# A change to a kernel

A Trainium2 kernel in Tile for eight cores. Each change is traced through the code before it is run; then its result is given, and at the end why.

## The inputs

From the reference program:

~~~python
D_MODEL = 1024
BATCH = 1
SEQ = 2048
DEPTH = 1
GRID_W = 64
CTX_LEN = 256
SSD_HEAD_DIM = 64
D_SSD = D_MODEL
SSD_HEADS = D_SSD // SSD_HEAD_DIM
D_STATE = 128
D_CONV = 5
CHUNK = 128
D_POOL = D_MODEL
POOL_WINDOWS = (2, 4, 8, 16)
N_POOL_GROUPS = len(POOL_WINDOWS)
POOL_GROUP_DIM = D_POOL // N_POOL_GROUPS
D_MIX = D_SSD + D_POOL
D_XBC = D_SSD + 2 * D_STATE
D_IN_PROJ = D_SSD + D_XBC + 2 * SSD_HEADS + D_POOL
D_FF = ((8 * D_MODEL // 3 + 255) // 256) * 256
DEEPNORM_ALPHA = (2 * DEPTH) ** 0.25
DEEPNORM_BETA = (8 * DEPTH) ** -0.25
LN_EPS = 1e-5
kernel_name = 'hybrid_ssd_pool_deepnorm_dit_block'
_first_inputs = setup_float32
_narrow_inputs = setup_float32
~~~

The reference program's inputs, by name, type and shape, before any split over the cores:

~~~text
x: bfloat16 [1, 2048, 1024]
c: bfloat16 [1, 1024]
ctx: bfloat16 [1, 256, 1024]
c_ctx: bfloat16 [1024]
emb_ln_g: bfloat16 [1024]
emb_ln_b: bfloat16 [1024]
w_ada: bfloat16 [1, 1024, 6144]
b_ada: bfloat16 [1, 6144]
in_proj: bfloat16 [1, 1024, 3360]
conv_w: bfloat16 [1, 5, 1280]
conv_b: bfloat16 [1, 1280]
dt_bias: bfloat16 [1, 2, 16]
a_log: bfloat16 [1, 2, 16]
d_skip: bfloat16 [1, 16]
ssd_norm_g: bfloat16 [1, 1024]
pool_w: bfloat16 [1, 4, 256, 256]
pool_scale: bfloat16 [1, 1024]
w_out: bfloat16 [1, 2048, 1024]
ln1_g: bfloat16 [1, 1024]
ln1_b: bfloat16 [1, 1024]
w_gate: bfloat16 [1, 1024, 2816]
w_up: bfloat16 [1, 1024, 2816]
w_down: bfloat16 [1, 2816, 1024]
ln2_g: bfloat16 [1, 1024]
ln2_b: bfloat16 [1, 1024]
~~~

## The kernel

This version passes the check below.

~~~python
import contextlib
import numpy as np
import ml_dtypes
import concourse.bass as bass
import concourse.tile as tile
from concourse import mybir
from concourse.kernels.custom_comms.mesh import tile_mesh_allgather_device, tile_mesh_alltoall_device
BF = mybir.dt.bfloat16
F32 = mybir.dt.float32
ACT = mybir.ActivationFunctionType
ALU = mybir.AluOpType
G8 = [list(range(8))]
ALPHA = 2.0 ** 0.25
EPS = 1e-5
AX = ("core_a", "core_b", "hbm")
ENG = mybir.EngineType
def input_shard_spec():
    return {
        "w_ada": (None, None, AX),
        "b_ada": (None, AX),
    }
def _consts():
    k = np.arange(128)[:, None]
    j = np.arange(128)[None, :]
    ident = (k == j)
    cb = np.concatenate([ident, k <= j, k >= j, k > j, k < j, np.ones((128, 128))], axis=1)
    cb = cb.astype(ml_dtypes.bfloat16)
    rows, cols = 32, 64
    ftab = np.zeros((8, 128, 32 + 64 + 4 + 16), np.float32)
    band = np.zeros((8, 128, 9, 128), np.float32)
    for r in range(8):
        h = (2, 4, 8, 16)[r // 2] // 2
        nr = np.minimum(np.arange(rows) + h, rows) - np.maximum(np.arange(rows) - h, 0)
        nq = np.minimum(np.arange(cols) + h, cols) - np.maximum(np.arange(cols) - h, 0)
        ftab[r, :, 0:32] = 1.0 / nr
        ftab[r, :, 32:96] = 1.0 / nq
        ftab[r, :, 96:98] = 0.0 if r == 0 else 1.0
        ftab[r, :, 98:100] = 0.0 if r == 7 else 1.0
        ftab[r, :, 100:116] = -(nr[:, None] * nq[None, :]).reshape(16, 128).T
        for e in range(9):
            dr = (k // 64) - (2 * (e - 4) + j // 64)
            dc = (k % 64) - (j % 64)
            band[r, :, e, :] = (dr >= -h) & (dr < h) & (dc >= -h) & (dc < h)
    band = band.reshape(8, 128, 1152).astype(ml_dtypes.bfloat16)
    return cb, ftab, band
class Sub:
    def __init__(self, pool, name, lo, hi, bufs=1):
        self.pool, self.name, self.off, self.hi, self.bufs, self.at = pool, name, lo, hi, bufs, {}
    def tile(self, shape, dt, name, tag=None):
        key = tag or name
        if key not in self.at:
            n = 4 if dt == F32 else 2
            for d in shape[1:]:
                n *= d
            self.at[key] = self.off
            self.off += self.bufs * ((n + 31) // 32 * 32)
            assert self.off <= self.hi, (self.name, name, self.off, self.hi)
        return self.pool.tile(shape, dt, name=name, tag=self.name + "_" + key, bufs=self.bufs, offset=self.at[key])
def kernel(tc, ins, outs):
    with tc.block(schedule_with_timeline_sim=True):
        _body(tc, ins, outs)
def _body(tc, ins, outs):
    nc = tc.nc
    out = outs[0]
    V, S, P, T, D = nc.vector, nc.scalar, nc.gpsimd, nc.tensor, nc.sync
    cb_np, ftab_np, band_np = _consts()
    cb_d = nc.inline_tensor(cb_np, "k_cb")
    ft_d = nc.inline_tensor(ftab_np, "k_ft")
    bd_d = nc.inline_tensor(band_np, "k_bd")
    pid = D.partition_id()
    pidv = V.partition_id()
    def gate(later, earlier):
        tc.add_manual_dep(later.ins, earlier.ins.name,
                          mybir.DependencyInfo(mybir.DependencyClass.Sync, mybir.DependencyReason.DATA), reason="order")
    def nosync(later, earlier):
        tc.add_manual_dep(later.ins, earlier.ins.name,
                          mybir.DependencyInfo(mybir.DependencyClass.NoSync, mybir.DependencyReason.DATA), reason="order")
    st = contextlib.ExitStack()
    with st:
        ar = st.enter_context(tc.sbuf_pool(name="ar", bufs=1))
        ps = st.enter_context(tc.psum_pool(name="ps", bufs=8))
        K = 1024
        O_WG = 23 * K
        O_S1 = O_WG + 8 * K
        O_S1R = O_S1 + 42 * K
        O_L1 = O_S1R + K
        O_L1R = O_L1 + 60 * K
        O_PL = O_L1R + 8 * K
        O_IG = O_PL + 22 * K + 512
        TOP = O_IG + 43 * K
        per = Sub(ar, "per", 0, O_WG)
        wgp = Sub(ar, "wgp", O_WG, O_S1)
        s1p = Sub(ar, "s1", O_S1, O_S1R)
        s1r = Sub(ar, "s1r", O_S1R, O_L1, 2)
        e1p = Sub(ar, "e1", O_L1, O_PL)
        l1p = Sub(ar, "l1", O_L1, O_L1R)
        l1r = Sub(ar, "l1r", O_L1R, O_PL, 2)
        plp = Sub(ar, "pl", O_PL, O_IG)
        l1x = Sub(ar, "l1x", O_L1, O_L1 + 9 * K)
        igp = Sub(ar, "ig", O_IG, TOP)
        wop = Sub(ar, "wop", TOP - 32 * K, TOP)
        s2a = Sub(ar, "s2a", O_PL, TOP - 32 * K - 5 * K)
        s2b = Sub(ar, "s2b", TOP - 32 * K - 5 * K, TOP - 32 * K, 2)
        wg2 = Sub(ar, "wg2", O_S1 + 44 * K, O_S1 + 76 * K, 4)
        s2r = Sub(ar, "s2r", O_S1 + 76 * K, O_S1 + 82 * K, 2)
        s2q = Sub(ar, "s2q", O_S1 + 82 * K, O_PL)
        s2p = Sub(ar, "s2", O_S1, O_S1 + 44 * K)
        def psum(dt=F32, tag="pt"):
            n = 512 if dt == F32 else 1024
            return ps.tile([128, n], dt, name=tag, tag=tag, bufs=2 if tag == "fl" else 3)
        rows1 = e1p.tile([128, 128], BF, name="rows1")
        rows2 = e1p.tile([128, 128], BF, name="rows2")
        cb = per.tile([128, 768], BF, name="cb")
        xt = e1p.tile([128, 2, 1024], BF, name="xt")
        D.dma_start(out=rows1[0:8, :], in_=ins["c"][0, :].rearrange("(k p) -> k p", p=128))
        S.dma_start(out=rows1[8:16, :], in_=ins["c_ctx"][:].rearrange("(k p) -> k p", p=128))
        S.dma_start(out=rows1[32:38, :], in_=ins["b_ada"][0].rearrange("(k p) -> k p", p=128))
        S.dma_start(out=rows1[16:24, :], in_=ins["emb_ln_g"][:].rearrange("(k p) -> k p", p=128))
        S.dma_start(out=rows1[24:32, :], in_=ins["emb_ln_b"][:].rearrange("(k p) -> k p", p=128))
        D.dma_start(out=cb[:], in_=cb_d[:, :])
        wada = e1p.tile([128, 8, 768], BF, name="wada")
        wv = ins["w_ada"][0].rearrange("(k p) n -> p k n", p=128)
        xv = ins["x"][0, bass.ds(pid * 256, 256), :].rearrange("(t p) d -> p t d", p=128)
        D.dma_start(out=wada[:, :, 0:384], in_=wv[:, :, 0:384])
        D.dma_start(out=xt[:, 0, :], in_=xv[:, 0, :])
        D.dma_start(out=wada[:, :, 384:768], in_=wv[:, :, 384:768])
        D.dma_start(out=xt[:, 1, :], in_=xv[:, 1, :])
        xh = e1p.tile([4, 1024], BF, name="xh")
        D.dma_start(out=xh[0:2, :], in_=ins["x"][0, bass.ds((pid * 256 + 2046) % 2048, 2), :])
        D.dma_start(out=xh[2:4, :], in_=ins["x"][0, bass.ds((pid * 256 + 256) % 2048, 2), :])
        ipv = ins["in_proj"][0].rearrange("(k p) n -> p k n", p=128)
        NW = 3 * 128 + 256 + 32
        wr = e1p.tile([128, 8, NW], BF, name="wr")
        cx = e1p.tile([128, 2, 1024], BF, name="cx")
        D.dma_start(out=wr[:, :, 384:672], in_=ipv[:, :, 2048:2336])
        P.dma_start(out=rows2[0:8, :], in_=ins["ln1_g"][0].rearrange("(k p) -> k p", p=128))
        P.dma_start(out=rows2[8:16, :], in_=ins["ln1_b"][0].rearrange("(k p) -> k p", p=128))
        P.dma_start(out=rows2[16:24, :], in_=ins["ssd_norm_g"][0].rearrange("(k p) -> k p", p=128))
        P.dma_start(out=rows2[24:32, :], in_=ins["pool_scale"][0].rearrange("(k p) -> k p", p=128))
        cwv = ins["conv_w"][0]
        P.dma_start(out=rows2[32:42, :], in_=cwv[:, 1024:1280].rearrange("k (b p) -> k b p", p=128))
        P.dma_start(out=rows2[42:44, :], in_=ins["conv_b"][0, 1024:1280].rearrange("(b p) -> b p", p=128))
        D.dma_start(out=rows2[44:49, :], in_=cwv[:, bass.ds(pid * 128, 128)])
        D.dma_start(out=rows2[49:50, :], in_=ins["conv_b"][0:1, bass.ds(pid * 128, 128)])
        ftab = s1p.tile([128, 116], F32, name="ftab")
        D.dma_start(out=ftab[:], in_=ft_d[bass.ds(pid, 1), :, :].rearrange("o p f -> p (o f)"))
        dtb = s1p.tile([128, 32], BF, name="dtb")
        P.dma_start(out=dtb[:], in_=ins["dt_bias"][:, :, :].rearrange("o d h -> o (d h)").to_broadcast([128, 32]))
        D.dma_start(out=cx[:], in_=ins["ctx"][0].rearrange("(t p) d -> p t d", p=128))
        alog = s1p.tile([128, 2, 2], BF, name="alog")
        dsk = s1p.tile([128, 1], BF, name="dsk")
        late = []
        late.append(D.dma_start(out=wr[:, :, 0:128], in_=ipv[:, :, bass.ds(pid * 128 + 1024, 128)]))
        late.append(D.dma_start(out=wr[:, :, 256:384], in_=ipv[:, :, bass.ds(pid * 128 + 2336, 128)]))
        late.append(D.dma_start(out=wr[:, :, 128:256], in_=ipv[:, :, bass.ds(pid * 128, 128)]))
        for d_ in range(2):
            late.append(D.dma_start(out=alog[:, d_, :], in_=ins["a_log"][0, d_:d_ + 1, bass.ds(pid * 2, 2)].to_broadcast([128, 2])))
        for h in range(2):
            late.append(D.dma_start(out=dsk[64 * h:64 * h + 64, :], in_=ins["d_skip"][0:1, bass.ds(pid * 2 + h, 1)].to_broadcast([64, 1])))
        ident = cb[:, 0:128]
        Uin = cb[:, 128:256]
        Lin = cb[:, 256:384]
        Mgt = cb[:, 384:512]
        Mlt = cb[:, 512:640]
        ones = cb[:, 640:768]
        eps2 = per.tile([128, 2], F32, name="eps2")
        V.memset(eps2[:, 0:1], EPS)
        V.memset(eps2[:, 1:2], -0.5)
        pt = psum(BF)
        T.transpose(pt[:, 0:38], rows1[0:38, :], ident[0:38, 0:38])
        colv = per.tile([128, 88], F32, name="colv")
        V.tensor_copy(colv[:, 0:38], pt[:, 0:38])
        embg, embb = colv[:, 16:24], colv[:, 24:32]
        sig = e1p.tile([128, 16], F32, name="sig")
        S.activation(sig[:], colv[:, 0:16], ACT.Exp, scale=-1.0)
        V.tensor_scalar(out=sig[:], in0=sig[:], scalar1=1.0, scalar2=None, op0=ALU.add)
        V.reciprocal(sig[:], sig[:])
        silc = e1p.tile([128, 2, 8], BF, name="silc")
        V.tensor_tensor(silc[:].rearrange("p a b -> p (a b)"), colv[:, 0:16], sig[:], op=ALU.mult)
        pt = psum()
        for b in range(6):
            for k in range(8):
                T.matmul(pt[:, 2 * b:2 * b + 2], wada[:, k, b * 128:(b + 1) * 128], silc[:, :, k], start=(k == 0), stop=(k == 7))
        modo = e1p.tile([128, 6, 2], F32, name="modo")
        mo_i = V.tensor_tensor(modo[:], pt[:, 0:12].rearrange("p (a b) -> p a b", b=2),
                               colv[:, 32:38].unsqueeze(2).broadcast_to([128, 6, 2]), op=ALU.add)
        mods = per.tile([128, 8, 12], F32, name="mods")
        tile_mesh_allgather_device(tc, mods[:], modo[:].rearrange("p a b -> p (a b)"), "R p f -> S p R f", replica_groups=G8, stream="m")
        def rstd(dst, var, np_):
            V.tensor_scalar(out=dst, in0=var, scalar1=EPS, scalar2=None, op0=ALU.add)
            P.tensor_tensor(dst, dst, eps2[0:np_, 1:2], op=ALU.pow)
        def ln_stats(x_ap, np_, mv, pool, nm):
            stt = pool.tile([128, 2, 6], F32, name="st_" + nm, tag="lnst")
            V.bn_stats(stt[0:np_, 0, :], x_ap[:, 0:512])
            V.bn_stats(stt[0:np_, 1, :], x_ap[:, 512:1024])
            V.bn_aggr(mv[0:np_, 0:2], stt[0:np_, :, :])
            rstd(mv[0:np_, 2:3], mv[0:np_, 1:2], np_)
        ownh = e1p.tile([128, 8, 4], BF, name="ownh")
        ownc = e1p.tile([128, 2, 8, 128], BF, name="ownc")
        xn = e1p.tile([128, 2, 1024], BF, name="xn")
        xg = igp.tile([128, 2, 8, 8, 128], BF, name="xg")
        for t in range(2):
            mv = s1r.tile([128, 3], F32, name="mv")
            ln_stats(xt[:, t, :], 128, mv, s1r, f"x{t}")
            V.tensor_scalar(out=xn[:, t, :], in0=xt[:, t, :], scalar1=mv[:, 0:1], scalar2=mv[:, 2:3], op0=ALU.subtract, op1=ALU.mult)
            pt = psum(BF)
            for k in range(8):
                T.transpose(pt[:, k * 128:(k + 1) * 128], xn[:, t, k * 128:(k + 1) * 128], ident)
            pv = pt[:].rearrange("p (k t) -> p k t", k=8)
            S.copy(ownc[:, t, 0:4, :], pv[:, 0:4, :])
            own_i = V.tensor_copy(ownc[:, t, 4:8, :], pv[:, 4:8, :])
        for t in range(2):
            tile_mesh_allgather_device(tc, xg[:, t].rearrange("p r k t -> p r (k t)"), ownc[:, t].rearrange("p k t -> p (k t)"), "R p f -> S p R f", replica_groups=G8, stream=f"x{t}")
        for n_, i in enumerate(late):
            gate(i, mo_i if n_ == 0 else own_i)
        m6 = mods[:].rearrange("p r (b c) -> p (r b) c", c=2)
        def mod(j, c):
            return m6[:, 8 * j:8 * j + 8, c]
        pt = psum(BF)
        T.transpose(pt[:, 0:50], rows2[0:50, :], ident[0:50, 0:50])
        V.tensor_copy(colv[:, 38:88], pt[:, 0:50])
        dg = s1p.tile([128, 3, 5, 128], BF, name="dg")
        for k in range(5):
            V.tensor_scalar(out=dg[:, 0, k, :], in0=ident, scalar1=colv[:, 70 + 2 * k:71 + 2 * k], scalar2=None, op0=ALU.mult)
            V.tensor_scalar(out=dg[:, 1, k, :], in0=ident, scalar1=colv[:, 71 + 2 * k:72 + 2 * k], scalar2=None, op0=ALU.mult)
            S.activation(dg[:, 2, k, :], ident, ACT.Copy, scale=colv[:, 82 + k:83 + k])
        mv = s1r.tile([128, 3], F32, name="mv")
        ln_stats(xh[:], 4, mv, s1r, "xh")
        xhn = e1p.tile([4, 1024], BF, name="xhn")
        V.tensor_scalar(out=xhn[:], in0=xh[:], scalar1=mv[0:4, 0:1], scalar2=mv[0:4, 2:3], op0=ALU.subtract, op1=ALU.mult)
        pt = psum(BF, "fl")
        for k in range(8):
            T.transpose(pt[:, k * 4:k * 4 + 4], xhn[:, k * 128:(k + 1) * 128], ident[0:4, 0:4])
        pv = pt[:, 0:32].rearrange("p (k t) -> p k t", k=8)
        V.tensor_copy(ownh[:], pv)
        def modvec(c, nm):
            g = per.tile([128, 8], F32, name="mg" + nm)
            s = per.tile([128, 8], F32, name="ms" + nm)
            V.scalar_tensor_tensor(out=g[:], in0=mod(1, c), scalar=1.0, in1=embg, op0=ALU.add, op1=ALU.mult)
            V.scalar_tensor_tensor(out=s[:], in0=mod(1, c), scalar=1.0, in1=embb, op0=ALU.add, op1=ALU.mult)
            V.tensor_tensor(s[:], s[:], mod(0, c), op=ALU.add)
            return g, s
        gx, sx = modvec(0, "x")
        sxb = e1p.tile([128, 8], BF, name="sxb")
        V.tensor_copy(sxb[:], sx[:])
        wp = igp.tile([128, 8, NW], BF, name="wp")
        for k in range(8):
            V.tensor_scalar(out=wp[:, k, 384:672], in0=wr[:, k, 384:672], scalar1=gx[:, k:k + 1], scalar2=None, op0=ALU.mult)
        bcol = s1p.tile([128, 5], F32, name="bcol")
        def colbias(i, c0, after=None):
            pt = psum(F32, "fl")
            cs = []
            for k in range(8):
                m_i = T.matmul(pt[:, 0:1], wr[:, k, c0:c0 + 128], sxb[:, k:k + 1], start=(k == 0), stop=(k == 7))
                if after is not None:
                    nosync(m_i, after)
                cs.append(m_i)
            V.tensor_copy(bcol[:, i:i + 1], pt[:, 0:1])
            return cs
        colbias(2, 384)
        colbias(3, 512)
        pt = psum()
        for k in range(8):
            T.matmul(pt[0:1, 0:32], sxb[:, k:k + 1], wr[:, k, 640:672], start=(k == 0), stop=(k == 7))
        brow = s1p.tile([1, 32], BF, name="brow")
        V.tensor_copy(brow[:], pt[0:1, 0:32])
        NS = 8 * 128 + 128
        sndt = s1p.tile([128, NS // 2], F32, name="sndt")
        snd = sndt[:].bitcast(BF)
        pre = e1p.tile([128, 2, 260], BF, name="pre")
        emask = ftab[:, 96:100]
        BCt = e1p.tile([128, 2, 256], BF, name="BCt")
        for b in range(2):
            pt = psum(F32, "stp")
            for k in range(8):
                T.matmul(pt[:, 0:256].rearrange("p (a b) -> p a b", a=2), wp[:, k, 384 + 128 * b:512 + 128 * b], ownc[:, :, k, :], start=(k == 0), stop=(k == 7))
            for k in range(8):
                T.matmul(pt[:, 256:260], wp[:, k, 384 + 128 * b:512 + 128 * b], ownh[:, k, :], start=(k == 0), stop=(k == 7))
            S.activation(pre[:, b, 2:258], pt[:, 0:256], ACT.Identity, bias=bcol[:, 2 + b:3 + b])
            V.tensor_scalar(out=pre[:, b, 0:2], in0=pt[:, 256:258], scalar1=bcol[:, 2 + b:3 + b], scalar2=emask[:, 0:1], op0=ALU.add, op1=ALU.mult)
            V.tensor_scalar(out=pre[:, b, 258:260], in0=pt[:, 258:260], scalar1=bcol[:, 2 + b:3 + b], scalar2=emask[:, 2:3], op0=ALU.add, op1=ALU.mult)
        pt = psum()
        for t in range(2):
            for k in range(8):
                T.matmul(pt[:, t * 32:t * 32 + 32], ownc[:, t, k, :], wp[:, k, 640:672], start=(k == 0), stop=False)
            T.matmul(pt[:, t * 32:t * 32 + 32], ones[0:1, :], brow[:, :], start=False, stop=True)
        V.tensor_tensor(sndt[:, 512:576].rearrange("p (a b) -> p a b", a=2), pt[:, 0:64].rearrange("p (a b) -> p a b", a=2),
                        dtb[:].unsqueeze(1).broadcast_to([128, 2, 32]), op=ALU.add)
        for b in range(2):
            pt = psum(F32, "stp")
            for k in range(5):
                T.matmul(pt[:, 0:256], dg[:, b, k, :], pre[:, b, k:k + 256], start=(k == 0), stop=(k == 4))
            S.activation(BCt[:, b, :], pt[:, 0:256], ACT.Silu, bias=colv[:, 80 + b:81 + b])
        V.tensor_copy(snd[:, 0:256], BCt[:, 1, :])
        pt = psum(BF)
        for t in range(2):
            T.transpose(pt[:, t * 128:(t + 1) * 128], BCt[:, 0, t * 128:(t + 1) * 128], ident)
        S.copy(snd[:, 256:512], pt[:, 0:256])
        pt = psum(F32, "stp")
        for t in range(2):
            T.matmul(pt[:, t * 128:(t + 1) * 128], BCt[:, 0, t * 128:(t + 1) * 128], BCt[:, 1, t * 128:(t + 1) * 128], start=True, stop=True)
        sv = snd[:, 512:1024].rearrange("p (c d f) -> p c d f", c=2, d=2)
        for d_ in range(2):
            V.tensor_tensor(sv[:, :, d_, :], pt[:, 0:256].rearrange("p (c f) -> p c f", c=2), (Uin, Lin)[d_].unsqueeze(1).broadcast_to([128, 2, 128]), op=ALU.mult)
        rcvt = s1p.tile([128, 8, NS // 2], F32, name="rcvt")
        rcv = rcvt[:].rearrange("p r f -> p (r f)").bitcast(BF).rearrange("p (r f) -> p r f", r=8)
        tile_mesh_allgather_device(tc, rcvt[:], sndt[:], "R p f -> S p R f", replica_groups=G8, stream="r")
        gc, sc_ = modvec(1, "c")
        cxT = e1p.tile([128, 8, 256], BF, name="cxT")
        for t in range(2):
            mv = s1r.tile([128, 3], F32, name="mv")
            ln_stats(cx[:, t, :], 128, mv, s1r, f"c{t}")
            cx_i = V.tensor_scalar(out=cx[:, t, :], in0=cx[:, t, :], scalar1=mv[:, 0:1], scalar2=mv[:, 2:3], op0=ALU.subtract, op1=ALU.mult)
        for kh in range(2):
            pt = psum(BF, "fl")
            for kk in range(4):
                for t in range(2):
                    T.transpose(pt[:, kk * 256 + t * 128:kk * 256 + t * 128 + 128], cx[:, t, (4 * kh + kk) * 128:(4 * kh + kk + 1) * 128], ident)
            for kk in range(4):
                k = 4 * kh + kk
                S.activation(cxT[:, k, :], pt[:, kk * 256:kk * 256 + 256], ACT.Identity, scale=gc[:, k:k + 1], bias=sc_[:, k:k + 1])
        def wscale(n_, c0):
            for k in range(8):
                V.tensor_scalar(out=wp[:, k, c0:c0 + 128], in0=wr[:, k, c0:c0 + 128], scalar1=gx[:, k:k + 1], scalar2=None, op0=ALU.mult)
            colbias(n_, c0)
        def proj_group(c0, fin, t, g, after=None, tag="fl"):
            pt = psum(F32, tag)
            for k in range(8):
                mm = T.matmul(pt[:].rearrange("p (a b) -> p a b", a=4), wp[:, k, c0:c0 + 128], xg[:, t, 4 * g:4 * g + 4, k, :], start=(k == 0), stop=(k == 7))
                if after is not None:
                    nosync(mm, after)
            return fin(t, g, pt[:].rearrange("p (a b) -> p a b", a=4)), mm
        def proj(c0, fin, after=None, tag="fl"):
            for t in range(2):
                for g in range(2):
                    r_ = proj_group(c0, fin, t, g, after, tag)
            return r_
        wscale(0, 0)
        xsp = s1p.tile([128, 2052], BF, name="xsp")
        P.memset(xsp[:, 0:2], 0.0)
        P.memset(xsp[:, 2050:2052], 0.0)
        xspv = xsp[:, 2:2050].rearrange("p (r t i) -> p t r i", t=2, i=128)
        xs_i, u_m = proj(0, lambda t, g, pv: S.activation(xspv[:, t, 4 * g:4 * g + 4, :], pv, ACT.Identity, bias=bcol[:, 0:1]), tag="stp")
        pt = psum()
        for t in range(2):
            for k in range(8):
                nosync(T.matmul(pt[:, t * 32:t * 32 + 32], cxT[:, k, 128 * t:128 + 128 * t], wr[:, k, 640:672], start=(k == 0), stop=(k == 7)), u_m)
        dtc = s1p.tile([128, 2, 2, 16], F32, name="dtc")
        V.tensor_tensor(dtc[:].rearrange("p a d h -> p a (d h)"), pt[:, 0:64].rearrange("p (a b) -> p a b", a=2), dtb[:].unsqueeze(1).broadcast_to([128, 2, 32]), op=ALU.add)
        xst = s1p.tile([128, 18, 128], BF, name="xst")
        cpre = e1p.tile([128, 2, 260], BF, name="cpre")
        P.memset(cpre[:, :, 0:2], 0.0)
        P.memset(cpre[:, :, 258:260], 0.0)
        ctB = e1p.tile([128, 256], BF, name="ctB")
        for b, (c0, dgi) in enumerate(((0, 2), (384, 0))):
            pt = psum(F32, "fl")
            for k in range(8):
                nosync(T.matmul(pt[:, 0:256], wr[:, k, c0:c0 + 128], cxT[:, k, :], start=(k == 0), stop=(k == 7)), u_m)
            S.copy(cpre[:, b, 2:258], pt[:, 0:256])
            pt = psum(F32, "fl")
            for k in range(5):
                T.matmul(pt[:, 0:256], dg[:, dgi, k, :], cpre[:, b, k:k + 256], start=(k == 0), stop=(k == 4))
            if b == 0:
                S.activation(xst[:, 0:2, :].rearrange("p a b -> p (a b)"), pt[:, 0:256], ACT.Silu, bias=colv[:, 87:88])
            else:
                cb_i = S.activation(ctB[:], pt[:, 0:256], ACT.Silu, bias=colv[:, 80:81])
        cBt = s1p.tile([128, 2, 128], BF, name="cBt")
        pt = psum(BF)
        for t in range(2):
            T.transpose(pt[:, t * 128:(t + 1) * 128], ctB[:, t * 128:(t + 1) * 128], ident)
        S.copy(cBt[:], pt[:, 0:256].rearrange("p (a b) -> p a b", a=2))
        for k in range(8):
            V.tensor_scalar(out=wp[:, k, 256:384], in0=wr[:, k, 256:384], scalar1=gx[:, k:k + 1], scalar2=None, op0=ALU.mult)
        colbias(4, 256)
        wscale(1, 128)
        egb = e1p.tile([128, 2, 1024], BF, name="egb")
        for i, n in enumerate(("emb_ln_g", "emb_ln_b")):
            gate(P.dma_start(out=egb[:, i, :], in_=ins[n][:].unsqueeze(0).to_broadcast([128, 1024])), mo_i)
        nosync(V.tensor_scalar(out=egb[:], in0=egb[:], scalar1=ALPHA, scalar2=None, op0=ALU.mult), cx_i)
        res = per.tile([128, 2, 1024], BF, name="res")
        for t in range(2):
            nosync(V.tensor_tensor(res[:, t, :], xn[:, t, :], egb[:, 0, :], op=ALU.mult), cx_i)
            V.tensor_tensor(res[:, t, :], res[:, t, :], egb[:, 1, :], op=ALU.add)
        cbf = s1p.tile([128, 3, 128], F32, name="cbf")
        P.tensor_copy(cbf[:], cb[:, 384:768].rearrange("p (a b) -> p a b", a=3))
        xsv = xst[:, 2:18, :].rearrange("p (t r) i -> p r t i", t=2)
        for g in range(4):
            pt = psum(F32, "stp")
            for k in range(5):
                T.matmul(pt[:], dg[:, 2, k, :], xsp[:, 512 * g + k:512 * g + k + 512], start=(k == 0), stop=(k == 4))
            cb_i = S.activation(xsv[:, 2 * g:2 * g + 2], pt[:].rearrange("p (r t i) -> p r t i", r=2, t=2), ACT.Silu, bias=colv[:, 87:88])
        xw = l1p.tile([128, 2, 18, 128], BF, name="xw")
        dtr = l1p.tile([128, 2, 18, 2], F32, name="dtr")
        rdt = rcvt[:, :, 512:576].rearrange("p r (c d h) -> p r c d h", c=2, d=2)
        for d_ in range(2):
            V.tensor_copy(dtr[:, d_, 0:2, :], dtc[:, :, d_, bass.ds(pidv * 2, 2)])
            for c in range(2):
                V.tensor_copy(dtr[:, d_, 2 + 8 * c:10 + 8 * c, :], rdt[:, :, c, d_, bass.ds(pidv * 2, 2)])
        ld_i = S.preload_act_table_set("natural_log_exp_and_others")
        nosync(ld_i, cb_i)
        f4 = lambda ap: ap.rearrange("p b c d -> p (b c d)")
        dt = l1p.tile([128, 2, 18, 2], F32, name="dt")
        sp1 = l1p.tile([128, 72], F32, name="sp1")
        sp2 = l1p.tile([128, 72], F32, name="sp2")
        V.tensor_scalar(out=sp1[:], in0=f4(dtr[:]), scalar1=0.0, scalar2=None, op0=ALU.max)
        V.scalar_tensor_tensor(out=sp2[:], in0=sp1[:], scalar=-2.0, in1=f4(dtr[:]), op0=ALU.mult, op1=ALU.add)
        ex_i = S.activation(sp2[:], sp2[:], ACT.Exp)
        nosync(ex_i, ld_i)
        S.activation(sp2[:], sp2[:], ACT.Ln, bias=1.0)
        V.tensor_tensor(f4(dt[:]), sp1[:], sp2[:], op=ALU.add)
        aneg = l1p.tile([128, 2, 2], F32, name="aneg")
        nosync(S.activation(aneg[:], alog[:], ACT.Exp), ld_i)
        al = l1p.tile([128, 2, 18, 2], F32, name="al")
        alb = l1p.tile([128, 2, 18, 2], BF, name="alb")
        for d_ in range(2):
            V.scalar_tensor_tensor(out=al[:, d_, :, :], in0=dt[:, d_, :, :], scalar=-1.0, in1=aneg[:, d_, :].unsqueeze(1).broadcast_to([128, 18, 2]), op0=ALU.mult, op1=ALU.mult)
        alb_i = V.tensor_copy(alb[:], al[:])
        pt = psum()
        af = al[:, 0, :, :].rearrange("p a b -> p (a b)")
        ab = al[:, 1, :, :].rearrange("p a b -> p (a b)")
        gtf, ltf, onf = (cbf[:, i, :] for i in range(3))
        T.matmul(pt[:, 0:36], gtf, af, start=True, stop=True)
        T.matmul(pt[:, 36:72], ltf, ab, start=True, stop=True)
        T.matmul(pt[:, 72:108], onf, af, start=True, stop=True)
        T.matmul(pt[:, 108:144], onf, ab, start=True, stop=True)
        ex = l1p.tile([128, 2, 2, 18, 2], F32, name="ex")
        S.activation(ex[:].rearrange("p a b c d -> p (a b c d)"), pt[:, 0:144], ACT.Exp)
        wnb = l1p.tile([128, 2, 18, 2], BF, name="wnb")
        V.tensor_tensor(f4(wnb[:]), ex[:, 0].rearrange("p b c d -> p (b c d)"), f4(dt[:]), op=ALU.mult)
        xtk = l1p.tile([128, 18, 128], BF, name="xtk")
        assert l1p.at['xw'] == O_L1
        for sl in ((0, 1, 2, 10, 3, 11), (4, 12, 5, 13, 6, 14), (7, 15, 8, 16, 9, 17)):
            pt = psum(BF)
            for q in range(6):
                T.transpose(pt[:, q * 128:(q + 1) * 128], xst[:, sl[q], :], ident)
            pv = pt[:, 0:768].rearrange("p (a b) -> p a b", b=128)
            if sl[0] == 0:
                S.copy(xtk[:, 0:2, :], pv[:, 0:2])
                S.copy(xtk[:, 2:18, :].rearrange("p (t r) i -> p r t i", t=2)[:, 0:2], pv[:, 2:6].rearrange("p (r t) i -> p r t i", t=2))
            else:
                S.copy(xtk[:, 2:18, :].rearrange("p (t r) i -> p r t i", t=2)[:, sl[0] - 2:sl[0] + 1], pv.rearrange("p (r t) i -> p r t i", t=2))
        def weigh(d_, c0, n):
            V.tensor_tensor(xw[:, d_, c0:c0 + n, :].rearrange("p c (h f) -> p (c h) f", f=64),
                            xtk[:, c0:c0 + n, :].rearrange("p c (h f) -> p (c h) f", f=64),
                            wnb[:, d_, c0:c0 + n, :].rearrange("p c h -> p (c h)").unsqueeze(2).broadcast_to([128, 2 * n, 64]), op=ALU.mult)
        for d_, c0, n in ((0, 0, 2), (1, 0, 2), (0, 2, 4), (0, 10, 4), (1, 6, 4), (1, 14, 4), (0, 6, 4), (0, 14, 4), (1, 2, 4), (1, 10, 4)):
            weigh(d_, c0, n)
        hb = l1p.tile([128, 2, 17, 128], BF, name="hb")
        def btok(slot):
            if slot < 2:
                return cBt[:, slot, :]
            t, r = (slot - 2) // 8, (slot - 2) % 8
            return rcv[:, r, 256 + 128 * t:384 + 128 * t]
        xslot = [2 + 8 * (c % 2) + c // 2 for c in range(16)]
        orders = [[0, 1] + xslot, [1, 0] + xslot[::-1]]
        for i in range(17):
            if i % 2 == 0:
                stp = psum(F32, "stp")[:].rearrange("p (a b) -> p a b", a=2)
                for i2 in range(i, min(i + 2, 17)):
                    for d_ in range(2):
                        sl = orders[d_][i2]
                        T.matmul(stp[:, i2 % 2, d_ * 128:(d_ + 1) * 128], btok(sl), xw[:, d_, sl, :], start=True, stop=True)
            pt = stp[:, i % 2, :]
            if i == 0:
                S.copy(hb[:, :, 0, :], pt[:, 0:256].rearrange("p (d f) -> p d f", d=2))
                continue
            for d_ in range(2):
                sl = orders[d_][i]
                for h in range(2):
                    V.scalar_tensor_tensor(out=hb[:, d_, i, h * 64:h * 64 + 64], in0=hb[:, d_, i - 1, h * 64:h * 64 + 64],
                                           scalar=ex[:, 1, d_, sl, h:h + 1],
                                           in1=pt[:, d_ * 128 + h * 64:d_ * 128 + h * 64 + 64], op0=ALU.mult, op1=ALU.add)
        band = plp.tile([128, 1152], BF, name="band")
        gate(D.dma_start(out=band[:], in_=bd_d[bass.ds(pid, 1), :, :].rearrange("o p f -> p (o f)")), u_m)
        norm = plp.tile([128, 2048], BF, name="norm")
        nosync(P.tensor_tensor(norm[:].rearrange("p (r c) -> p r c", c=64), ftab[:, 0:32].unsqueeze(2).broadcast_to([128, 32, 64]),
                               ftab[:, 32:96].unsqueeze(1).broadcast_to([128, 32, 64]), op=ALU.mult), cx_i)
        cnt = plp.tile([128, 16, 128], BF, name="cnt")
        nosync(P.tensor_tensor(cnt[:], ident.unsqueeze(1).broadcast_to([128, 16, 128]), ftab[:, 100:116].unsqueeze(2).broadcast_to([128, 16, 128]), op=ALU.mult), cx_i)
        utok = plp.tile([128, 16, 128], BF, name="utok")
        utv = utok[:].rearrange("p (r t) i -> p t r i", t=2)
        ub = s1p.tile([128, 2048], BF, name="ub")
        for t in range(2):
            for g in range(2):
                uch = l1r.tile([128, 4, 128], BF, name="uch")
                proj_group(256, lambda t, g, pv: S.activation(uch[:], pv, ACT.Identity, bias=bcol[:, 4:5]), t, g)
                pt = psum(BF, "fl")
                for q in range(4):
                    T.transpose(pt[:, q * 128:q * 128 + 128], uch[:, q, :], ident)
                S.copy(utv[:, t, 4 * g:4 * g + 4, :], pt[:, 0:512].rearrange("p (a b) -> p a b", a=4))
        xdt = l1p.tile([128, 2, 18, 128], BF, name="xdt")
        Gm = l1p.tile([128, 2, 4, 2, 2, 2, 128], BF, name="Gm")
        CT2 = [plp.tile([128, 4, 2, 2, 2, 128], BF, name="CT0"), l1x.tile([128, 4, 2, 2, 2, 128], BF, name="CT1")]
        ygs = l1p.tile([128, 2, 8, 128], BF, name="ygs")
        yr = per.tile([128, 2, 8, 128], BF, name="yr")
        def prep(t, k, z_s):
            s0 = 2 + 8 * t + 2 * k
            am = l1r.tile([128, 2, 2, 2, 128], BF, name="am")
            for d_ in range(2):
                V.tensor_tensor(am[:, d_].rearrange("p a b f -> p (a b) f"), (Mgt, Mlt)[d_].unsqueeze(1).broadcast_to([128, 4, 128]),
                                alb[:, d_, s0:s0 + 2, :].rearrange("p c h -> p (c h)").unsqueeze(2).broadcast_to([128, 4, 128]), op=ALU.mult)
            pe = psum()
            for q in range(2):
                for h in range(2):
                    o = pe[:, q * 256 + h * 128:q * 256 + h * 128 + 128]
                    T.matmul(o, am[:, 0, q, h, :], Uin, start=True, stop=False)
                    T.matmul(o, am[:, 1, q, h, :], Lin, start=False, stop=True)
            E_ = l1r.tile([128, 2, 2, 128], BF, name="E_")
            e_i = S.activation(E_[:].rearrange("p a b c -> p (a b c)"), pe[:], ACT.Exp)
            if z_s is not None:
                nosync(e_i, z_s)
            for q in range(2):
                cm = rcv[:, 2 * k + q, 512 + 256 * t:768 + 256 * t].rearrange("p (d f) -> p d f", d=2)
                V.tensor_tensor(Gm[:, t, k, q], E_[:, q].unsqueeze(2).broadcast_to([128, 2, 2, 128]),
                                cm.unsqueeze(1).broadcast_to([128, 2, 2, 128]), op=ALU.mult)
            for q in range(2):
                pe = psum()
                for d_ in range(2):
                    for h in range(2):
                        T.matmul(pe[:, (2 * d_ + h) * 128:(2 * d_ + h) * 128 + 128], alb[:, d_, s0 + q, h:h + 1].broadcast_to([128, 128]), (Uin, Lin)[d_], start=True, stop=True)
                ct = CT2[t][:, k, q].rearrange("p d h f -> p (d h) f")
                e_i = S.activation(ct.rearrange("p a f -> p (a f)"), pe[:], ACT.Exp)
                if z_s is not None:
                    nosync(e_i, z_s)
                CT = rcv[:, 2 * k + q, 128 * t:128 * t + 128]
                (V if t else P).tensor_tensor(ct, ct, CT.unsqueeze(1).broadcast_to([128, 4, 128]), op=ALU.mult)
            return e_i
        def xdtw(d_, s0):
            P.tensor_tensor(xdt[:, d_, s0:s0 + 4, :].rearrange("p c (h f) -> p (c h) f", f=64),
                            xtk[:, s0:s0 + 4, :].rearrange("p c (h f) -> p (c h) f", f=64),
                            dt[:, d_, s0:s0 + 4, :].rearrange("p c h -> p (c h)").unsqueeze(2).broadcast_to([128, 8, 64]), op=ALU.mult)
        def prep_t(t, z_s=None):
            nonlocal_e = None
            for g in range(2):
                for d_ in range(2):
                    xdtw(d_, 2 + 8 * t + 4 * g)
                for k in (2 * g, 2 * g + 1):
                    nonlocal_e = prep(t, k, z_s)
            return nonlocal_e
        def y_t(t, e_i):
            for g in range(2):
                z_s = S.activation(zs[:, t, 4 * g:4 * g + 4, :], zs[:, t, 4 * g:4 * g + 4, :], ACT.Silu)
                nosync(z_s, e_i)
                yp = psum(F32, "stp")
                for q4 in range(4):
                    k, q = 2 * g + q4 // 2, q4 % 2
                    sl = 2 + 8 * t + 4 * g + q4
                    c = 2 * (4 * g + q4) + t
                    yo = yp[:, q4 * 128:(q4 + 1) * 128]
                    for h in range(2):
                        hs = slice(64 * h, 64 * h + 64)
                        for d_ in range(2):
                            T.matmul(yo[hs, :], xdt[:, d_, sl, hs], Gm[:, t, k, q, h, d_, :], start=(d_ == 0 and q4 == 0), stop=False, skip_group_check=True)
                    for h in range(2):
                        hs = slice(64 * h, 64 * h + 64)
                        for d_ in range(2):
                            T.matmul(yo[hs, :], hb[:, d_, (c + 1, 16 - c)[d_], hs], CT2[t][:, k, q, d_, h, :], start=False, stop=(d_ == 1), skip_group_check=True)
                yv = ygs[:, t, 4 * g:4 * g + 4, :].rearrange("p a b -> p (a b)")
                V.scalar_tensor_tensor(out=yv, in0=xst[:, 2 + 8 * t + 4 * g:6 + 8 * t + 4 * g, :].rearrange("p a b -> p (a b)"), scalar=dsk[:, 0:1], in1=yp[:], op0=ALU.mult, op1=ALU.add)
                y_i = V.tensor_tensor(yv, yv, zs[:, t, 4 * g:4 * g + 4, :].rearrange("p a b -> p (a b)"), op=ALU.mult)
            tile_mesh_alltoall_device(tc, yr[:, t], ygs[:, t], replica_groups=G8, stream=f"y{t}")
            return y_i
        prep_t(0)
        zs = l1p.tile([128, 2, 8, 128], BF, name="zs")
        z_i, _ = proj(128, lambda t, g, pv: S.activation(zs[:, t, 4 * g:4 * g + 4, :], pv, ACT.Identity, bias=bcol[:, 1:2]))
        for b in range(4):
            pt = psum(F32, "fl")
            for q in range(4):
                T.matmul(pt[:, q * 128:q * 128 + 128], utok[:, 4 * b + q, :], cnt[:, 4 * b + q, :], start=(q == 0), stop=False, skip_group_check=True)
            ins_ = list(range(max(0, 4 * b - 4), min(16, 4 * b + 8)))
            for c in ins_:
                lo, hi = max(4 * b, c - 4), min(4 * b + 3, c + 4)
                T.matmul(pt[:, (lo - 4 * b) * 128:(hi + 1 - 4 * b) * 128], utok[:, c, :], band[:, (lo - c + 4) * 128:(hi - c + 5) * 128],
                         start=False, stop=(c == ins_[-1]), skip_group_check=True)
            V.tensor_tensor(ub[:, 512 * b:512 * b + 512], pt[:], norm[:, 512 * b:512 * b + 512], op=ALU.mult)
        dr = per.tile([128, 8, 256], BF, name="dr")
        tile_mesh_alltoall_device(tc, dr[:], ub[:].rearrange("p (r i) -> p r i", r=8), replica_groups=G8, stream="d")
        e_i = prep_t(1)
        mgb = s1p.tile([128, 2, 8], BF, name="mgb")
        gr = per.tile([128, 2, 1024], BF, name="gr")
        for i, j in enumerate((2, 5)):
            V.tensor_copy(mgb[:, i, :], mod(j, 0))
            for hf in range(2):
                pt = psum(F32, "fl")
                for q in range(4):
                    T.matmul(pt[:, q * 128:(q + 1) * 128], mgb[:, i, 4 * hf + q:4 * hf + q + 1].broadcast_to([128, 128]), ident, start=True, stop=True)
                S.copy(gr[:, i, 512 * hf:512 * hf + 512], pt[:])
        wo = wop.tile([128, 16, 1024], BF, name="wo", tag="wo")
        wov = ins["w_out"][0].rearrange("(k p) n -> p k n", p=128)
        for k in (8, 10, 12, 14, 0, 2, 4, 6):
            D.dma_start(out=wo[:, k:k + 2, :], in_=wov[:, k:k + 2, :])
        pw = per.tile([128, 4, 2, 256], BF, name="pw")
        gate(D.dma_start(out=pw[:], in_=ins["pool_w"][0].rearrange("g (k p) o -> p g k o", p=128)), u_m)
        wgu = []
        gv = ins["w_gate"][0].rearrange("(k p) n -> p k n", p=128)
        uv = ins["w_up"][0].rearrange("(k p) n -> p k n", p=128)
        def load_wgu(pool, i):
            t = pool.tile([128, 2, 8, 256], BF, name="wgu", tag="wgu")
            i1 = D.dma_start(out=t[:, 0], in_=gv[:, :, 256 * i:256 * i + 256])
            i2 = D.dma_start(out=t[:, 1], in_=uv[:, :, 256 * i:256 * i + 256])
            if i == 0 or i >= 2:
                gate(i1, alb_i if i == 0 else y_i)
                gate(i2, alb_i if i == 0 else y_i)
            wgu.append(t)
        load_wgu(wgp, 0)
        load_wgu(s2a, 1)
        y_t(0, e_i)
        y_i = y_t(1, e_i)
        for i in range(2, 11):
            load_wgu((wg2, wg2, wg2, wg2, wgp, s2a)[(i - 2) % 6], i)
        rowb = s2q.tile([128, 4, 1024], BF, name="rowb")
        for i, n in enumerate(("ln1_g", "ln1_b", "ln2_g", "ln2_b")):
            gate(D.dma_start(out=rowb[:, i, :], in_=ins[n][0:1, :].to_broadcast([128, 1024])), y_i)
        wd = []
        dv = ins["w_down"][0].rearrange("(k p) n -> p k n", p=128)
        for i in range(11):
            wd.append(s2p.tile([128, 2, 1024], BF, name=f"wd{i}"))
            gate(D.dma_start(out=wd[i][:], in_=dv[:, 2 * i:2 * i + 2, :]), y_i)
        g2c = s2a.tile([128, 8], F32, name="g2c")
        s2c = s2a.tile([128, 8], F32, name="s2c")
        V.scalar_tensor_tensor(out=g2c[:], in0=mod(4, 0), scalar=1.0, in1=colv[:, 38:46], op0=ALU.add, op1=ALU.mult)
        V.scalar_tensor_tensor(out=s2c[:], in0=mod(4, 0), scalar=1.0, in1=colv[:, 46:54], op0=ALU.add, op1=ALU.mult)
        V.tensor_tensor(s2c[:], s2c[:], mod(3, 0), op=ALU.add)
        for k in range(8):
            if k % 2:
                S.activation(wo[:, k, :], wo[:, k, :], ACT.Copy, scale=colv[:, 54 + k:55 + k])
            else:
                P.tensor_scalar(out=wo[:, k, :], in0=wo[:, k, :], scalar1=colv[:, 54 + k:55 + k], scalar2=None, op0=ALU.mult)
        pT = s2a.tile([128, 8, 256], BF, name="pT")
        for g in range(4):
            pt = psum(F32, "fl")
            for o in range(2):
                for k in range(2):
                    T.matmul(pt[:, o * 256:o * 256 + 256], pw[:, g, k, o * 128:o * 128 + 128], dr[:, 2 * g + k, :], start=(k == 0), stop=(k == 1))
            for o in range(2):
                S.activation(pT[:, 2 * g + o, :], pt[:, o * 256:o * 256 + 256], ACT.Copy, scale=colv[:, 62 + 2 * g + o:63 + 2 * g + o])
        H = lambda hf: slice(hf * 512, hf * 512 + 512)
        def p_part(t):
            for hf in range(2):
                pt = psum(F32, "fl")
                for k in range(8):
                    T.matmul(pt[:], pT[:, k, t * 128:t * 128 + 128], wo[:, 8 + k, H(hf)], start=(k == 0), stop=(k == 7))
                xb = s2b.tile([128, 512], F32, name="xb")
                V.tensor_tensor(xb[:], pt[:], gr[:, 0, H(hf)], op=ALU.mult)
                V.tensor_tensor(res[:, t, H(hf)], xb[:], res[:, t, H(hf)], op=ALU.add)
        hT = s2a.tile([128, 8, 256], BF, name="hT")
        xh1 = s2a.tile([128, 2, 1024], BF, name="xh1")
        def y_part(t):
            sq = s2a.tile([128, 8, 128], BF, name="sq", tag="sq")
            V.tensor_tensor(sq[:], yr[:, t], yr[:, t], op=ALU.mult)
            pt = psum()
            for r in range(8):
                T.matmul(pt[:, 0:1], sq[:, r, :], ones[:, 0:1], start=(r == 0), stop=(r == 7))
            rsy = s2b.tile([128, 1], F32, name="rsy")
            V.tensor_scalar(out=rsy[:], in0=pt[:, 0:1], scalar1=1.0 / 1024, scalar2=EPS, op0=ALU.mult, op1=ALU.add)
            P.tensor_tensor(rsy[:], rsy[:], eps2[:, 1:2], op=ALU.pow)
            x1 = s2a.tile([128, 1024], F32, name="x1", tag="x1")
            stt = s2b.tile([128, 2, 6], F32, name="st2", tag="lnst")
            for hf in range(2):
                pt = psum()
                for k in range(8):
                    T.matmul(pt[:], yr[:, t, k, :], wo[:, k, H(hf)], start=(k == 0), stop=(k == 7))
                V.scalar_tensor_tensor(out=x1[:, H(hf)], in0=pt[:], scalar=rsy[:, 0:1], in1=gr[:, 0, H(hf)], op0=ALU.mult, op1=ALU.mult)
                V.tensor_tensor(x1[:, H(hf)], x1[:, H(hf)], res[:, t, H(hf)], op=ALU.add)
                V.bn_stats(stt[:, hf, :], x1[:, H(hf)])
            mv = s2b.tile([128, 3], F32, name="mv2")
            V.bn_aggr(mv[:, 0:2], stt[:])
            rstd(mv[:, 2:3], mv[:, 1:2], 128)
            for hf in range(2):
                V.tensor_scalar(out=xh1[:, t, H(hf)], in0=x1[:, H(hf)], scalar1=mv[:, 0:1], scalar2=mv[:, 2:3], op0=ALU.subtract, op1=ALU.mult)
        def h_part(t, after=None):
            pt = psum(BF)
            for k in range(8):
                tr_i = T.transpose(pt[:, k * 128:(k + 1) * 128], xh1[:, t, k * 128:(k + 1) * 128], ident)
                if after is not None:
                    nosync(tr_i, after)
            for k in range(8):
                o, i_ = hT[:, k, t * 128:(t + 1) * 128], pt[:, k * 128:(k + 1) * 128]
                if k % 2 == 0:
                    S.activation(o, i_, ACT.Identity, bias=s2c[:, k:k + 1], scale=g2c[:, k:k + 1])
                else:
                    hT_i = V.tensor_scalar(out=o, in0=i_, scalar1=g2c[:, k:k + 1], scalar2=s2c[:, k:k + 1], op0=ALU.mult, op1=ALU.add)
            return hT_i
        aT = s2q.tile([128, 22, 256], BF, name="aT")
        def gate_up(f, t0, n):
            pt = psum(F32, "stp")
            i, f2 = f // 2, f % 2
            for gu in range(2):
                for k in range(8):
                    g_m = T.matmul(pt[:, gu * 256:gu * 256 + n], wgu[i][:, gu, k, f2 * 128:f2 * 128 + 128], hT[:, k, t0:t0 + n], start=(k == 0), stop=(k == 7))
            sg = s2r.tile([128, 256], BF, name="sg")
            S.activation(sg[:, 0:n], pt[:, 0:n], ACT.Silu)
            V.tensor_tensor(aT[:, f, t0:t0 + n], pt[:, 256:256 + n], sg[:, 0:n], op=ALU.mult)
            return g_m
        p_part(0)
        y_part(0)
        p_part(1)
        h_part(0)
        y_part(1)
        for f in range(4):
            g_m = gate_up(f, 0, 128)
        hT_i = h_part(1, g_m)
        for f in range(4):
            gate_up(f, 128, 128)
        for f in range(4, 22):
            gate_up(f, 0, 256)
            for ff in ((f, f - 4) if f < 8 else (f,)):
                nosync(V.tensor_tensor(wd[ff // 2][:, ff % 2, :], wd[ff // 2][:, ff % 2, :], gr[:, 1, :], op=ALU.mult), hT_i)
        r2 = s2q.tile([128, 2, 1024], BF, name="r2")
        nosync(V.tensor_scalar(out=rowb[:, 0:2, :], in0=rowb[:, 0:2, :], scalar1=ALPHA, scalar2=None, op0=ALU.mult), hT_i)
        for t in range(2):
            V.tensor_tensor(r2[:, t, :], xh1[:, t, :], rowb[:, 0, :], op=ALU.mult)
            V.tensor_tensor(r2[:, t, :], r2[:, t, :], rowb[:, 1, :], op=ALU.add)
        ov = out[0].rearrange("(r t p) d -> t p r d", r=8, t=2)
        ogt = wop.tile([128, 2, 8, 1024], BF, name="ogt", tag="wo")
        for t in range(2):
            stt = s2r.tile([128, 2, 6], F32, name="st2", tag="lnst")
            pts = []
            for hf in range(2):
                pt = psum()
                T.matmul(pt[:], ident, r2[:, t, H(hf)], start=True, stop=False)
                for f in range(22):
                    T.matmul(pt[:], aT[:, f, t * 128:t * 128 + 128], wd[f // 2][:, f % 2, H(hf)], start=False, stop=(f == 21))
                V.bn_stats(stt[:, hf, :], pt[:])
                pts.append(pt)
            mv = s2r.tile([128, 4], F32, name="mv2")
            V.bn_aggr(mv[:, 0:2], stt[:])
            rstd(mv[:, 2:3], mv[:, 1:2], 128)
            V.scalar_tensor_tensor(out=mv[:, 3:4], in0=mv[:, 0:1], scalar=-1.0, in1=mv[:, 2:3], op0=ALU.mult, op1=ALU.mult)
            xo = s2r.tile([128, 1024], BF, name="xo")
            S.activation(xo[:, H(0)], pts[0][:], ACT.Identity, bias=mv[:, 3:4], scale=mv[:, 2:3])
            V.tensor_scalar(out=xo[:, H(1)], in0=pts[1][:], scalar1=mv[:, 0:1], scalar2=mv[:, 2:3], op0=ALU.subtract, op1=ALU.mult)
            for hf in (1, 0):
                V.tensor_tensor(xo[:, H(hf)], xo[:, H(hf)], rowb[:, 2, H(hf)], op=ALU.mult)
                V.tensor_tensor(xo[:, H(hf)], xo[:, H(hf)], rowb[:, 3, H(hf)], op=ALU.add)
            tile_mesh_allgather_device(tc, ogt[:, t], xo[:], "R p f -> S p R f", replica_groups=G8, stream=f"o{t}")
            D.dma_start(out=ov[t], in_=ogt[:, t])
~~~

## The check

Each version is built for the chip and then run in the instruction-level simulator with its race detector on. The run must end, and the outputs must be finite and agree with the reference within bounds. A version can fail by a data race, a semaphore race, a deadlock, NaN or inf, wrong values, a read of memory that it has not written, or a refusal by the build. The simulator fills memory that was never written with NaN and refuses most reads of bytes that still belong to an earlier tile. Tile gives a tile its slot at its first write; tiles of one tag take their slots in the order in which the code first writes them, while other ready work may be reordered; a deadlock over slots is found when the kernel is built. The race detector takes semaphore waits and drains, with what follows from them, as order. Queue order serves between TensorE's matmuls and transposes, except in the row-tile case below; on another engine it does not order a compute instruction's write after an earlier compute instruction's read, whatever the distance. It also counts as data races, when nothing orders them, two engines on one PSUM bank and 32-partition quadrant, reads included; two matmuls from different row tiles of one tiling mode into one bank and quadrant; and two Pool instructions in which different Q7 cores both read or both write the same 16 partitions, the cores being counted from each operand's start partition. A wait on an engine's compute instruction covers its earlier compute instructions. Most reads of SBUF or PSUM bytes last written under another tensor's name are refused, padding included.

## Change 1, to the kernel above

~~~diff
--- before.py
+++ after.py
@@ -4,6 +4,7 @@
 import concourse.bass as bass
 import concourse.tile as tile
 from concourse import mybir
+from concourse.libnrt import PhysicalAddress, get_dma_mask_from_physical, logical_to_physical_core_id
 from concourse.kernels.custom_comms.mesh import tile_mesh_allgather_device, tile_mesh_alltoall_device
 BF = mybir.dt.bfloat16
 F32 = mybir.dt.float32
@@ -56,10 +57,22 @@
             self.off += self.bufs * ((n + 31) // 32 * 32)
             assert self.off <= self.hi, (self.name, name, self.off, self.hi)
         return self.pool.tile(shape, dt, name=name, tag=self.name + "_" + key, bufs=self.bufs, offset=self.at[key])
+def to_rank0(tc, dst, src, stream):
+    with tc.collective(replica_groups=G8, sems=1, shared_outs=[dst], stream=stream) as cc:
+        for arm in tc.SwitchCoreId([ENG.Pool]):
+            r = arm.logical % 8
+            core = lambda j: logical_to_physical_core_id(arm.logical - r + j, arm.node_id_4)
+            pa = PhysicalAddress.from_phys(core(0), node_id=arm.node_id_4)
+            cc.remote_dma(dst[:, r], src, remote_sem=cc.sems[0], pid=pa.pnc, routing_id=pa.rid,
+                          dma_engine_mask=get_dma_mask_from_physical(int(arm) % 128, core(0)))
+            if r == 0:
+                n = sum(get_dma_mask_from_physical(core(j), core(0)).bit_count() for j in range(8))
+                cc.wait_inc(cc.sems[0], n, acquire=[dst])
 def kernel(tc, ins, outs):
-    with tc.block(schedule_with_timeline_sim=True):
-        _body(tc, ins, outs)
-def _body(tc, ins, outs):
+    blk = contextlib.ExitStack()
+    blk.enter_context(tc.block(schedule_with_timeline_sim=True))
+    _body(tc, ins, outs, blk)
+def _body(tc, ins, outs, blk):
     nc = tc.nc
     out = outs[0]
     V, S, P, T, D = nc.vector, nc.scalar, nc.gpsimd, nc.tensor, nc.sync
@@ -733,5 +746,9 @@
             for hf in (1, 0):
                 V.tensor_tensor(xo[:, H(hf)], xo[:, H(hf)], rowb[:, 2, H(hf)], op=ALU.mult)
                 V.tensor_tensor(xo[:, H(hf)], xo[:, H(hf)], rowb[:, 3, H(hf)], op=ALU.add)
-            tile_mesh_allgather_device(tc, ogt[:, t], xo[:], "R p f -> S p R f", replica_groups=G8, stream=f"o{t}")
-            D.dma_start(out=ov[t], in_=ogt[:, t])
+            if t == 0:
+                tile_mesh_allgather_device(tc, ogt[:, t], xo[:], "R p f -> S p R f", replica_groups=G8, stream=f"o{t}")
+                D.dma_start(out=ov[t], in_=ogt[:, t])
+        blk.close()
+        to_rank0(tc, ogt[:, 1], xo[:], "o1")
+        D.dma_start(out=ov[1], in_=ogt[:, 1])
~~~

### Trace

**Step 1. The diff, hunk by hunk.**
- Import: three names from `concourse.libnrt`, all used only in the new helper.
- `to_rank0`: a collective with one semaphore, `shared_outs=[dst]`, a per-core switch on Pool, one `remote_dma` per core, and a `wait_inc` only where `r == 0`.
- `kernel` and `_body`: the scheduling block moves into an `ExitStack` named `blk`, which is passed down.
- Tail: for `t == 0` the allgather into `ogt[:, 0]` and the store to `ov[0]` stay. For `t == 1` the block is closed, `to_rank0(tc, ogt[:, 1], xo[:], "o1")` runs, then `D.dma_start(out=ov[1], in_=ogt[:, 1])`.
- Touched: `ogt` (pool `wop`, tag `wo`), `xo` (pool `s2r`), one new semaphore, half of `out`. No PSUM bank and no pool offset changes.

**Step 2. Do the names and shapes hold?**
`ogt` is `[128, 2, 8, 1024]` BF, so `ogt[:, 1]` is `[128, 8, 1024]` and `dst[:, r]` is `[128, 1024]`. `xo` is `[128, 1024]` BF. Source and destination agree: 2048 bytes on each of 128 partitions, one dtype, both in SBUF. `r = arm.logical % 8` lies in 0..7, inside the axis of 8. After the loop, Python's `xo` is the tile of `t == 1`, which is the one wanted. Shapes close on these lines.

**Step 3. Is `xo` still alive and complete when it is sent?**
`xo` comes from `s2r`, which has 2 buffers, and is made twice, so the trip at `t = 1` takes its own slot and nothing later claims that tag. Its last writes are the two `V.tensor_tensor` lines for each half, the final one for `hf = 0` with `rowb[:, 3, H(hf)]`. The send reads all of `xo[:]`, so Tile has the dependency on both halves. Moving the send after `blk.close()` puts it later in the program and leaves that dependency in place. Nothing writes `xo` afterwards.

**Step 4. Does closing the block early break the pools?**
The pools `ar` and `ps` are entered in `st` inside `_body`, after `blk`. `blk.close()` runs while `with st:` is still open, so `ogt` and `xo` are still allocated for the last two statements. How `tc.block` treats tiles that outlive it is not printed, so no finding rests on it. `kernel` does not close `blk` again, and `_body` closes it exactly once, after the loop.

**Step 5. Who sends where, core by core?**
- Core 0: `r = 0`, `core(0)` is itself; it sends `xo` to `dst[:, 0]` on core 0, then waits.
- Core 1: `r = 1`, the target is `core(0)`; it writes `dst[:, 1]` on core 0. No wait.
- Core 4: the target is `core(0)`; it writes `dst[:, 4]` on core 0. No wait.
- Core 7: the target is `core(0)`; it writes `dst[:, 7]` on core 0. No wait.

Every `remote_dma` has `pa = PhysicalAddress.from_phys(core(0), ...)`. So on core 0, slices 0..7 of `ogt[:, 1]` are all filled. On cores 1..7, no `remote_dma` from any core targets their `ogt[:, 1]`.

**Step 6. Can the wait on core 0 hang or be met early?**
The wait is `cc.wait_inc(cc.sems[0], n, acquire=[dst])` with `n` the sum over `j` of the bit counts of `get_dma_mask_from_physical(core(j), core(0))`. Each sender passes `get_dma_mask_from_physical(int(arm) % 128, core(0))`. If `int(arm) % 128` is the sender's physical id, the two lists of masks are the same and the total equals the increments, provided each DMA engine posts one. The Trainium skill's DMA page says that each participating engine's last descriptor is a strongly ordered +1, so a count over all participating engines means that all data has landed. What `remote_dma` does with the mask is not printed. As printed, the counts match and the semaphore is waited for on one core only.

**Step 7. Could a sender overwrite core 0's `wo` before core 0 is done with it?**
`ogt` shares tag `wo` with the `wo` tile, and `wop` has one buffer. The last reads of `wo` are the matmuls in `p_part` and `y_part`. The `t = 0` allgather is the first write of `ogt`, so core 0 must have released `wo` by then. `shared_outs=[dst]` names the shared output for the new collective, and its ready handshake is not printed. A sender reaches the new collective after the `t = 0` collective in program order. No fault is shown here.

**Step 8. What does the last store read on each core?**
`D.dma_start(out=ov[1], in_=ogt[:, 1])` stands outside the switch and outside any test on rank, so all eight cores run it.

On core 0 it reads bytes filled by the eight sends, behind the acquire of `dst`.

On core 1, who wrote `ogt[:, 1]`? The allgather at `t = 0` writes only `ogt[:, t]`, which is `ogt[:, 0]`. In bytes, `ogt[:, 0]` is 0..16383 of the slot in each partition and `ogt[:, 1]` is 16384..32767. The removed statement was the allgather for `t = 1`, the one writer of the upper half on cores 1..7. By Step 5 the new helper writes there only on core 0.

**Step 9. What lies in those bytes on cores 1..7?**
The slot is `TOP - 32 * K` to `TOP`. The earlier tile of tag `wo` is `wo`, `[128, 16, 1024]` BF, also 32768 bytes per partition. The upper half is `wo[:, 8:16, :]`, loaded by the DMAs for k = 8, 10, 12, 14 and read in `p_part` as `wo[:, 8 + k, H(hf)]`. After the slot passes to `ogt`, that half still holds `w_out` rows written under the name `wo`. The store reads it under the name `ogt`. The check refuses most reads of bytes last written under another tensor's name.

Could `shared_outs=[dst]` count as a write on every core? It declares where peers may write; no data moves into cores 1..7 by any printed line. The only `acquire` is under `if r == 0`. The suspicion stands: the source of the store on seven cores is stale.

**Step 10. Would it matter if only core 0's output were compared?**
The values on core 0 would be right. The refused read is a matter of the read itself and would stop the run on the other cores whatever is compared. If the read were let through and all cores compared, half of `out` on cores 1..7 would hold `w_out` values, which is wrong but finite.

**Step 11. Weighing.**
The stale read on cores 1..7 is certain on every schedule, since no instruction on any core writes those bytes under `ogt`. The unprinted behaviour of the switch, the handshake and the block closing could stop the build or hang, but no printed line shows it. Wrong values would only follow if the read were allowed. The forecast is a refused read of another tile's data at the store of `ogt[:, 1]` on the cores other than 0.

Verdict before the run: it reads memory that it has not written, or goes out of bounds (chance of passing: 12 in 100).

### Result

The version read memory that it had not written, or went out of bounds.

~~~text
concourse.bass_interp.WorkerFailure: Worker process crashed during simulation: 2 (exit code 1), 3 (exit code 1), 4 (exit code 1), 5 (exit code 1), 6 (exit code 1), 7 (exit code 1), 8 (exit code 1)
Worker 2 raised RuntimeError: Attempt to read data for sbuf tensor ogt_2349 (id: 181) accessed memory that's potentially conflicting with
- wo_1353 (line 59, id: 109)
(The other workers' errors are in this exception's `raised`, and on stderr.)
~~~

## Trying a fix

Steps 8 and 9 found this fault. The message ties them to `ogt_2349` (id 181) reading bytes of `wo_1353` (id 109). The failed workers 2 to 8 are seven, likely cores 1 to 7, which `to_rank0` never fills. Only core 0 may store, behind its acquire.

~~~diff
--- before.py
+++ after.py
@@ -752,3 +752,5 @@
         blk.close()
         to_rank0(tc, ogt[:, 1], xo[:], "o1")
-        D.dma_start(out=ov[1], in_=ogt[:, 1])
+        for arm in tc.SwitchCoreId([ENG.Pool]):
+            if arm.logical % 8 == 0:
+                P.dma_start(out=ov[1], in_=ogt[:, 1])
~~~

The seven cores without data no longer read `ogt[:, 1]`, and core 0 reads it after the join, so its store waits for the count announced with `acquire=[dst]`. The store moves to Pool because the switch covers Pool. Two risks remain: the arms of cores 1 to 7 are empty, and `ov[1]` stays unwritten on cores 1 to 7, which fails if their outputs are compared. The aim of the change speaks for core 0 alone being compared. Chance of passing: 72 in 100.

The patched version passed the check.

The run confirms that a store of `ogt[:, 1]` on core 0 alone ends the refused read; nothing was run on a chip. The patch cures the fault and keeps the change's aim. It gives up `ov[1]` on cores 1 to 7, where nothing writes it now, and the pass suggests that this half is not compared there. The move of the store from `D` to `P` was not tested alone.

## Why change 1 failed

The checker's rule, given under "The check" and borne out by the message, decides it: most reads of bytes last written under another tensor's name are refused, this store's among them. Before the change the `t == 1` allgather protected these lines, since it wrote `ogt[:, 1]` on every core before the store. No wait could replace it: a count moves no data.

On a chip (not run) the stale read would by the code give those seven cores finite wrong rows and leave core 0's alone, so only the checker objects.

The trace in hindsight. The forecast was right. Steps 8 and 9 decided it, and the recounted 16384 and 32768 bytes hold. Two steps are false. Step 5, "then waits": `cc.wait_inc` executes nothing by default; core 0's later read of `dst`, the store, waits. Step 6, "the semaphore is waited for on one core only": the join pads the other arms, so a dependent after it waits for the largest total on every core. Neither touches the finding. Step 6 left `remote_dma`'s use of the mask open, and Steps 4 and 7 the block's closing and the handshake; the patched version's pass answers these for the simulator only.

To carry over. When an all-cores collective is replaced by one that delivers to a single rank, check that each later read of its destination that another core still runs has a writer before it on that core, under that tensor's name.
